# A change to a kernel

A Trainium2 kernel in raw Bass. Each change is traced through the code before it is run; then its result is given, and at the end why.

## The inputs

From the reference program:

~~~python
D_MODEL = 1024
BATCH = 1
SEQ = 1024
DEPTH = 1
DEC_BATCH = 8
DEC_SEQ = 1
PAST_LEN = 2048
PAGE_SIZE = 128
HEAD_DIM = 64
N_Q_HEADS = 8
N_KV_HEADS = 2
GQA_GROUP = N_Q_HEADS // N_KV_HEADS
ATTN_WIDTH = N_Q_HEADS * HEAD_DIM
KV_WIDTH = N_KV_HEADS * HEAD_DIM
WINDOW = 128
ROT_DIM = HEAD_DIM // 4
ROPE_THETA = 500000.0
N_REC_HEADS = 4
REC_DK = 128
REC_DV = 128
REC_WIDTH = N_REC_HEADS * REC_DK
REC_VWIDTH = N_REC_HEADS * REC_DV
REC_CHUNK = 64
MIX_WIDTH = ATTN_WIDTH + REC_VWIDTH
IN_SIZES = (ATTN_WIDTH, KV_WIDTH, KV_WIDTH, REC_WIDTH, REC_WIDTH, REC_VWIDTH, REC_VWIDTH)
IN_WIDTH = sum(IN_SIZES)
SPLIT_POINTS = tuple(int(s) for s in np.cumsum(IN_SIZES)[:-1])
D_FF = -(-8 * D_MODEL // (3 * 256)) * 256
EPS = 1e-6
kernel_name = 'hymba_swa_sink_hgrn2_decode_step'
F32 = jnp.float32
_drawn_inputs = setup_inputs
def setup_inputs(seed: int = 0) -> dict:
    key = jax.random.key(seed)
    ks = jax.random.split(key, 20)
    w_keep = min(WINDOW, PAST_LEN)
    nrm = jax.random.normal
    return {
        'x_prompt': nrm(ks[0], (BATCH, SEQ, D_MODEL), F32),
        'x_sample': nrm(ks[1], (DEC_BATCH, DEC_SEQ, D_MODEL), F32),
        'cache_k_win': nrm(ks[2], (DEPTH, DEC_BATCH, w_keep, N_KV_HEADS, HEAD_DIM), F32),
        'cache_v_win': nrm(ks[3], (DEPTH, DEC_BATCH, w_keep, N_KV_HEADS, HEAD_DIM), F32),
        'state_hgrn': 0.5 * nrm(ks[4], (DEPTH, DEC_BATCH, N_REC_HEADS, REC_DK, REC_DV), F32),
        'w_in': nrm(ks[5], (DEPTH, D_MODEL, IN_WIDTH), F32) * D_MODEL ** -0.5,
        'w_out': nrm(ks[6], (DEPTH, MIX_WIDTH, D_MODEL), F32) * MIX_WIDTH ** -0.5,
        'w_gate': nrm(ks[7], (DEPTH, D_MODEL, D_FF), F32) * D_MODEL ** -0.5,
        'w_up': nrm(ks[8], (DEPTH, D_MODEL, D_FF), F32) * D_MODEL ** -0.5,
        'w_down': nrm(ks[9], (DEPTH, D_FF, D_MODEL), F32) * D_FF ** -0.5,
        'norm_pre_mix': 1.0 + 0.02 * nrm(ks[10], (DEPTH, D_MODEL), F32),
        'norm_post_mix': 1.0 + 0.02 * nrm(ks[11], (DEPTH, D_MODEL), F32),
        'norm_pre_ffn': 1.0 + 0.02 * nrm(ks[12], (DEPTH, D_MODEL), F32),
        'norm_post_ffn': 1.0 + 0.02 * nrm(ks[13], (DEPTH, D_MODEL), F32),
        'attn_sinks': nrm(ks[14], (DEPTH, N_Q_HEADS), F32),
        'rec_lb': 0.5 * nrm(ks[15], (DEPTH + 1, REC_WIDTH), F32),
        'rec_out_norm': 1.0 + 0.02 * nrm(ks[16], (DEPTH, N_REC_HEADS, REC_DV), F32),
    }
def setup_inputs(seed=0):
    import zlib
    import numpy as np
    out = dict(_drawn_inputs(seed))
    spreads = {}
    factors = {'norm_post_mix': 3.39,
     'norm_pre_ffn': 3.478,
     'norm_post_ffn': 4.751,
     'attn_sinks': 3.609,
     'rec_out_norm': 3.352}
    for name, (base, spread) in spreads.items():
        noise = np.random.default_rng([zlib.crc32(name.encode()), seed]).standard_normal(out[name].shape)
        drawn = base * np.exp(spread * noise) if base else spread * noise
        out[name] = __import__('jax').numpy.asarray(drawn.astype(out[name].dtype))
    for name, factor in factors.items():
        out[name] = (out[name] * factor).astype(out[name].dtype)
    return out
~~~

## The kernel

This version passes the check below. Parts that the changes do not touch are left out, as marked.

~~~python
import math
import numpy as np
import concourse.bass as bass
from concourse import mybir
F32 = mybir.dt.float32
F32R = mybir.dt.float32r
U8 = mybir.dt.uint8
ALU = mybir.AluOpType
ACT = mybir.ActivationFunctionType
AX = mybir.AxisListType
P = 128
DM = 1024
SEQ, DECB = 1024, 8
ROWS = SEQ + DECB
KT = DM // P
HD, NQ, NKV = 64, 8, 2
GRP = NQ // NKV
WIN = 128
# ... lines 19 to 21 left out
CH = 3
# ... lines 23 to 32 left out
NEG = -1.0e30
# ... lines 34 to 45 left out
RG = 3
# ... lines 47 to 60 left out
HALF = ROWS // 2
OSLOTS = QUADS * NOUT
HALVES = FT // 2
EARLY = 8
NEED_MIX = (2, 4, 6, 6)
DR, DH = 4, 4
# ... lines 67 to 77 left out
COPY_AT = {v: n + 1 for n, v in enumerate(COPIED)}
# ... lines 79 to 81 left out
ADD_AT = {v: n + 1 for n, v in enumerate(ADDED)}
# ... lines 83 to 86 left out
PIX = {v: n for n, v in enumerate(PRODS)}
# ... lines 88 to 90 left out
JIX = {v: n for n, v in enumerate(JOBS)}
# ... lines 92 to 103 left out
    earlier = [v for v in JOBS[:n] if ring(v) == ring(job)]
# ... lines 105 to 113 left out
READ_AT = {v: n + 1 for n, v in enumerate(READS)}
PIECES = ("11", "22", "12", "21")
GATE_AT = {v: n + 1 for n, v in enumerate(v for v in READS if v[0] in PIECES and v[1] % 2 == 0)}
HIDDEN_AT = {v: n + 1 for n, v in enumerate(v for v in READS if v[0] in PIECES and v[1] % 2)}
# ... lines 118 to 136 left out
PRE_MIX, POST_MIX, PRE_FFN, POST_FFN = range(4)
def rows_of(i):
    return (P * i, P if i < NBLK else DECB)
def shape_constants():
    ident = np.eye(P, dtype=np.float32)
    half = ROT // 2
    q = WIN + np.arange(WIN)[:, None]
    k = np.arange(2 * WIN)[None, :]
    band = (k <= q) & (q - k < WIN)
    amask = np.where(band, 0.0, NEG).astype(np.float32)
# ... lines 147 to 152 left out
    cos, sin = np.ones((P, ROWS), np.float32), np.zeros((P, ROWS), np.float32)
    for b in range(0, P, HD):
        for d in range(ROT):
            cos[b + d], sin[b + d] = np.cos(ang[d % half]), np.sin(ang[d % half]) * (-1 if d < half else 1)
    return {"c_ident": ident, "c_amask": amask, "c_lmask": lmask, "c_cos": cos, "c_sin": sin}
def build(nc, t_in, t_out):
    base = (nc.sbuf_base + 31) // 32 * 32
    end = nc.sbuf_top // 32 * 32
    def at(name, shape, dt, offset):
        size = math.prod(shape[1:]) * (1 if dt == U8 else 4)
        assert offset + size <= end, (name, offset + size - end)
        return nc.alloc_sbuf_tensor_at(name, shape, dt, offset=offset), (offset + size + 31) // 32 * 32
    o = base
    act_hi, o = at("act_hi", [P, KT, ROWS], F32R, o)
    act_lo, o = at("act_lo", [P, KT, ROWS], F32R, o)
    at_mix = o
    mix, o = at("mix", [P, KT, ROWS], F32, o)
# ... lines 170 to 182 left out
    orow = small("orow", [P, 2, HD])
# ... lines 184 to 207 left out
    sinkc = small("sinkc", [DECB * NQ, 1])
    sst = small("sst", [P, 8])
    lmask, o = at("lmask", [P, LEVELS, P], U8, o)
# ... lines 211 to 217 stand in the diff
    r_q, o = at("r_q", [P, ROWS], F32, o)
    r_f, o = at("r_f", [P, ROWS], F32, o)
    at_th = o
    th, o = at("th", [P, 2, CW], F32, o)
    r0, o = at("r0", [P, ROWS], F32, o)
    at_att = o
    sm, o = at("sm", [P, 2, 2 * WIN], F32, o)
    prob, o = at("prob", [P, 2, 2 * WIN], F32, o)
    pt, o = at("pt", [P, 4, P], F32, o)
    amask, o = at("amask", [P, 2 * WIN], F32, o)
# ... lines 228 to 237 left out
    cos, oo = at("cos", [P, ROWS], F32, at_krow)
    sin, oo = at("sin", [P, ROWS], F32, oo)
    kwin, oo = at("kwin", [P, P], F32, at_krow - 2 * 4096)
    kn_s, _ = at("kn_s", [DECB, P], F32, oo)
    lmask32, oo = at("lmask32", [P, LEVELS, P], F32, at_krow - 4096 + 32)
    assert oo <= at_krow
    xr = [at(f"xr{i}", [P, DM], F32, offset)[0] for i, offset in enumerate((at_hq, at_hg, at_hg + 4096))]
# ... lines 245 to 251 stand in the diff
        return mix[:, k, cols(c)]
    vs, oo = at("vs", [P, DECB, P], F32, at_att)
    px, oo = at("px", [DECB * NQ, P], F32, oo)
# ... lines 255 to 260 left out
    ib, _ = at("ib", [P, DECB, P], F32, region + 8256)
# ... lines 262 to 267 left out
    s4_hi, _ = at("s4_hi", [P, 4, HALF], F32R, at_s4)
    mix_r, _ = at("mix_r", [P, KT, ROWS], F32R, at_mix)
# ... lines 270 to 280 left out
    e_buf, _ = at("e_buf", [P, HALF], F32, o)
# ... lines 282 to 285 left out
    f_buf, _ = at("f_buf", [P, 512], F32, at_sqs + piece_bytes)
    v1s = [at(f"v1_{i}", [P, HALF], F32, offset)[0] for i, offset in enumerate(v1_at)]
    rawx, _ = at("rawx", [P, 2, KT, P], F32, at_z1 + 4 * piece_bytes)
# ... lines 289 to 297 left out
    p_late, _ = at("p_late", [P, HALF], F32, v1_at[6])
    p_pq, _ = at("p_pq", [P, HALF], F32, at_pq)
    p_z2, _ = at("p_z2", [P, HALF], F32, at_z2)
# ... lines 301 to 310 left out
    a_ring, _ = at("a_ring", [P, DH, 2, HALF], F32R, region)
    b_ring = [(w_hi[:, (2 + n) % 4, 0:4].rearrange("p k n -> p (k n)"), w_lo[:, (2 + n) % 4, 0:4].rearrange("p k n -> p (k n)"))
              for n in range(DH)]
    act_hi32, _ = at("act_hi32", [P, KT, ROWS], F32, base)
    act_lo32, _ = at("act_lo32", [P, KT, ROWS], F32, base + 4 * KT * ROWS)
# ... lines 316 to 323 left out
    t_lo, _ = at("t_lo", [P, HALVES, 512], F32R, at_rawx + 2 * 4096)
# ... lines 325 to 330 left out
    def a_first(m):
        return (slice(None), m, slice(HALF, ROWS)) if m < 8 else (slice(None), m - 8, slice(0, HALF))
# ... lines 333 to 341 left out
    h_d = nc.dram_tensor("h_scratch", (FT, P, ROWS), F32).ap()
    hs_d = nc.dram_tensor("h_sums", (len(SUMS), HALVES, P, HALF), F32).ap()
    td_d = nc.dram_tensor("w_sums", (len(WSUMS), HALVES, P, 512), F32).ap()
    pair = [nc.alloc_psum_tensor(f"pair{i}", [P, 2, 512], F32) for i in range(4)]
    bank = [pair[i // 2][:, i % 2, :] for i in range(8)]
# ... lines 347 to 352 stand in the diff
    def state(c):
        return states[:, c - 1, :]
    def x_rows(i):
# ... lines 356 to 358 left out
    def sem(name):
        if name not in sems:
            sems[name] = nc.alloc_semaphore(name)
        return sems[name]
    w_in = t_in["w_in"][0]
    w_out = t_in["w_out"][0]
    def cols(c):
        return slice(CW * c, CW * c + CW)
    def quad(j):
        return slice(QW * (QUADS - 1 - j), QW * (QUADS - j))
    def half_rows(ij):
        return slice(HALF, ROWS) if ij[0] == "1" else slice(0, HALF)
    def ffn_tile(m, ij):
        return m + HALVES * (ij[1] == "2")
    def stored(m, ij, sums=False):
# ... lines 374 to 378 left out
    def pieces_stored(engine):
        for m in (HALVES - 2, HALVES - 1):
            for ij in PIECES:
                engine.wait_ge(sem(f"h_out{m % 2}_{ij}"), stored(m, ij, True))
# ... lines 383 to 398 left out
    def weight_parts(n):
        dst = raw[:, n % 2]
        if n < NIN:
            kind, m = TILES[n]
            if kind == "q":
                return [(dst[:, :, HD * g:HD * g + HD],
                         w_in[:, CQ + HD * (m + GRP * g):CQ + HD * (m + GRP * g) + HD].rearrange("(k p) n -> p k n", p=P))
                        for g in range(NKV)]
# ... lines 407 to 409 left out
        part = [(dst[HD * g:HD * g + HD, 0:4, :],
                 w_out[HD * GRP * g:HD * GRP * (g + 1), c:c + P].rearrange("(t p) n -> p t n", p=HD)) for g in range(NKV)]
# ... lines 412 to 414 left out
    for n in range(N12):
        slot_total[n % 2] += 16 * len(weight_parts(n))
        raw_count.append(slot_total[n % 2])
# ... lines 418 to 424 left out
    def split_at(tick):
        out = [n for n, t in ((4, 19), (5, 21), (NIN, 118), (NIN + 1, 121), (NIN + 2, 124), (NIN + 3, 126), (NIN + 4, 128),
                              (NIN + 5, 130)) if t == tick]
        if tick % 6 == 1 and 6 <= tick // 6 + 2 < NIN:
            out.append(tick // 6 + 2)
# ... lines 430 to 437 left out
    def slot_tiles(slot):
        return [NIN + 6 + k for k, v in enumerate((1, 3)) if v == slot]
    def early_weights(slot):
        return [("X", q) for q, v in enumerate((28, 29)) if v == slot]
# ... lines 442 to 444 left out
    def attention_steps(tick):
        d = tick - AT0
        out = []
        if d % 2 == 0:
            for step, i in (("PT", d // 2 - 1), ("OT", d // 2 - 2), ("S", d // 2)):
                if 0 <= i < NITEM:
                    out.append((step, i))
        else:
            for step, i in (("PV", (d - 3) // 2), ("Q", (d + 1) // 2)):
                if 0 <= i < NITEM:
                    out.append((step, i))
        return out
    def recurrence_steps(tick):
# ... lines 458 to 472 stand in the diff
        return {"rq": r_q, "rf": r_f, "rg": r_f if m else r_i}[kind][:, cols(c)]
# ... lines 474 to 484 stand in the diff
        out = []
        d = tick - SA0
        out += [(s,) for s, v in (("ks_t", 0), ("s_score", 2), ("s_turn", 4), ("s_back", 6), ("s_out", 7)) if d == v]
# ... lines 488 to 525 left out
    for v, (p, m) in enumerate(STEPS):
        landed[a_slot(v)[1]] += 16
        a_count.append(landed[a_slot(v)[1]])
        landed[B_SEM[v % DR]] += 16 * {"M5": 2, "M6": 0}.get(p, 1)
        b_count.append(landed[B_SEM[v % DR]])
# ... lines 531 to 538 left out
    def block_rows(b):
        r = (HALF if b < 2 else 0) + QW * (b % 2)
        return slice(r, r + QW)
# ... lines 542 to 548 left out
    def _(sp):
# ... lines 550 to 554 left out
        def load_x(c, k0, k1):
            sp.dma_start(mix[:, k0:k1, cols(c)], chunk_major(c)[:, k0:k1, :]).then_inc(sem(f"x0_in{c}" if c else f"fw_in{k0 // 2}"), 16)
# ... lines 557 to 572 left out
        sp.wait_ge(sem("pool_set"), 2)
        for dst, src in ((cos, t_in["c_cos"]), (sin, t_in["c_sin"])):
            for b in range(0, P, HD):
# ... lines 576 to 580 left out
        for dst, src in ((amask[:], t_in["c_amask"]), (lmask32[:], t_in["c_lmask"]),
# ... lines 582 to 589 left out
        for tick in range(TICKS):
# ... lines 591 to 595 left out
            if tick == 30:
                sp.wait_ge(sem("v_rows"), 3)
                sp.dma_start(t_out["v_p"].rearrange("o b w n d -> (o b w) (n d)"), vrow[:, NBLK - 1, :]).then_inc(sem("stored"), 16)
                for new, out in ((kn_s[:, :], "k_s"), (vrow[0:DECB, NBLK, :], "v_s")):
                    sp.dma_start(t_out[out][0, :, WIN - 1].rearrange("b n d -> b (n d)"), new).then_inc(sem("stored"), 16)
            if tick == 34:
                for cache, out in (("cache_k_win", "k_s"), ("cache_v_win", "v_s")):
                    sp.dma_start(t_out[out][0, :, 0:WIN - 1].rearrange("b w n d -> b (w n d)"),
                                 t_in[cache][0, :, 1:WIN].rearrange("b w n d -> b (w n d)")).then_inc(sem("win_out"), 16)
# ... lines 605 to 672 left out
        def store_h(m, ij):
            sp.wait_ge(sem("hid"), HIDDEN_AT[ij, 2 * m + 1])
            sp.dma_start(h_d[ffn_tile(m, ij)][:, half_rows(ij)], piece(m, ij)).then_inc(sem(f"h_out{m % 2}_{ij}"), 16)
# ... lines 676 to 698 left out
        def load_a(v):
# ... lines 700 to 715 left out
            else:
# ... lines 717 to 720 left out
                else:
                    ij = {"M1": "22", "M2": "22", "M5": "12", "M6": "21", "M7": "11"}[p]
                    sp.wait_ge(sem(f"h_out{m % 2}_{ij}"), stored(m, ij, True))
# ... lines 724 to 754 left out
        def store_sums(m):
            order = ((("M6", "21"), ("M5", "12"), ("M1", "22"), ("M2", "e"), ("M7", "e")) if m < EARLY // 2 else
                     (("M1", "e"), ("M6", "21"), ("M5", "12"), ("M2", "22"), ("M7", "11")))
            for n, (p, ij) in enumerate(order):
# ... lines 759 to 762 left out
                else:
                    sp.dma_start(dst, piece(m, ij)).then_inc(sem(f"h_out{m % 2}_{ij}"), 16)
# ... lines 765 to 772 left out
        def store_quarters(m):
            for n, (p, x) in enumerate((("M1", f_buf[:]), ("M4", w_quarter[2]), ("M6", w_quarter[1]), ("M7", w_quarter[3]),
# ... lines 775 to 804 left out
                store_sums(HALVES - 1)
        sp.wait_ge(sem("y_out"), 16 * 12)
    @blk.gpsimd
# ... lines 808 to 817 stand in the diff
            for step in recurrence_steps(tick):
                if step[0] == "prep":
                    h = step[1]
# ... lines 821 to 829 left out
            for step in sample_steps(tick):
                if step[0] == "ks_t":
                    pool.wait_ge(sem("at_out"), NITEM)
                    pool.memset(qp[:], 0.0).then_inc(sem("pool_set"), 1)
# ... lines 834 to 890 left out
        for k in range(0, KT, 2):
            add_to_x2(1, k, slice(HALF, ROWS))
# ... lines 893 to 896 left out
    def _(act):
        def copy(out, in_):
            return act.activation(out, in_, ACT.Copy)
        def weight_hi(n):
# ... lines 901 to 911 left out
            copy(hi, raw[:, n % 2]).then_inc(sem("w_hi_done"), 1)
# ... lines 913 to 915 left out
        def first_high(c, ks):
            if c:
                act.wait_ge(sem(f"x0_in{c}"), 16)
            for k in ks:
                if c == 0 and k % 2 == 0:
                    act.wait_ge(sem(f"fw_in{k // 2}"), 16)
                act.activation(act_hi[:, k, cols(c)], x_tile(k, c), ACT.Copy, scale=gain[:, PRE_MIX, k:k + 1]).then_inc(sem("n_hi"), 1)
# ... lines 923 to 928 left out
        def row_spread(g):
            r = P * RG * g
            w = min(P * RG, ROWS - r)
            act.wait_ge(sem("r_bc"), g + 1)
            copy(r0[:, r:r + w], bank[7][:, 0:w]).then_inc(sem("r0_done"), 1)
# ... lines 934 to 960 left out
        def mix_high(i):
# ... lines 962 to 964 left out
            copy(act_hi[:, 0:4, cols(c)], mix[:, 0:4, cols(c)]).then_inc(sem("mix_hi"), 1)
            act.wait_ge(sem("th_read"), units_before(SILU, UNITS - CH + i + 1))
            if c == CH - 1:
                act.wait_ge(sem("mix_done"), 1)
            copy(act_hi[:, 4:8, cols(c)], mix[:, 4:8, cols(c)]).then_inc(sem("mix_hi"), 1)
        for tick in range(TICKS):
# ... lines 971 to 981 left out
            for n in split_at(tick):
                weight_hi(n)
            for step in rot_steps(tick):
# ... lines 985 to 996 stand in the diff
                    if n == 4:
                        copy(vrow[:, b0:b0 + 4, :], BR.rearrange("p (b d) -> p b d", b=4)).then_inc(sem("v_rows"), 1)
                    else:
                        copy(vrow[0:DECB, b0, :], BR[0:DECB, 0:P]).then_inc(sem("v_rows"), 1)
                if step[0] == "kw":
                    act.wait_ge(sem("kw_mm"), 1)
                    copy(kn_s[:, :], BR[0:DECB, P:2 * P])
                    copy(kc_s[:], kraw[:, SEQ:ROWS]).then_inc(sem("kc_saved"), 1)
                    copy(kwin[:], BR[:, 0:P]).then_inc(sem("kw_out"), 1)
            for step, i in attention_steps(tick):
                t, j, e = i // NBLK, i % NBLK, i % 2
                k0 = WIN if j == 0 else 0
                if step == "Q":
# ... lines 1010 to 1012 left out
                    copy(q_hi[:, e, :], mix[:, t, P * j:P * j + P]).then_inc(sem("q_high"), 1)
                elif step == "S":
                    act.wait_ge(sem("at_max"), i + 1)
                    if i:
                        act.wait_ge(sem("at_pt"), i)
                    for g in range(NKV):
                        act.activation(prob[:, g, k0:], sm[:, g, k0:], ACT.Exp, bias=negm[:, e, g:g + 1], scale=SCALE,
                                       accum_out=den[:, e, g:g + 1])
                    act.activation(esk[:, e, :], tsum[:, e, :], ACT.Exp).then_inc(sem("at_exp"), 1)
                elif step == "PT":
# ... lines 1023 to 1028 left out
                    copy(pv[:, :, kb:, :], bv[:, :, kb:, :]).then_inc(sem("at_ptc"), 1)
                elif step == "OT":
                    act.wait_ge(sem("at_ot"), i + 1)
                    copy(mix[:, t, P * j:P * j + P], BO[:, P:2 * P]).then_inc(sem("at_out"), 1)
            for step in recurrence_steps(tick):
                h = step[1]
                if step[0] in ("ita", "itb"):
                    a = step[0] == "itb"
                    act.wait_ge(sem("i_turned"), 2 * h + a + 1)
# ... lines 1038 to 1044 stand in the diff
                    act.wait_ge(sem("k_turned"), 2 * h + a + 1)
                    copy(krow[:, 4 * a:4 * a + 4, :], BR.rearrange("p (b d) -> p b d", b=4)).then_inc(sem("k_rows"), 1)
                if step[0] == "o":
                    act.wait_ge(sem("o_mm"), h + 1)
                    for c in range(NBLK):
                        ins = act.activation(ast[:, c, :], BL[c // 4][:, P * (c % 4):P * (c % 4) + P], ACT.Square,
                                             accum_out=oss[:, c:c + 1])
                    ins.then_inc(sem("o_ss"), 1)
                    root(ostd[:], oss[:], 1.0 / (4 * RD), "o_ss", h + 1).then_inc(sem("o_std"), 1)
            for step in sample_steps(tick):
                if step[0] == "ks_t":
                    act.wait_ge(sem("win_k"), 16)
                    act.wait_ge(sem("kc_saved"), 1)
                    copy(kst[:, :, 0], kc_s[:]).then_inc(sem("ks_cols"), 1)
                if step[0] == "s_score":
                    act.wait_ge(sem("s_mm"), 1)
                    copy(stx[:], BO[:, 0:DECB * NQ]).then_inc(sem("s_act"), 1)
# ... lines 1062 to 1066 left out
                if step[0] == "s_back":
                    act.wait_ge(sem("s_mm"), 3)
                    copy(ptx[:], BP[:, 0:DECB * NQ]).then_inc(sem("s_act"), 1)
# ... lines 1070 to 1074 left out
            if tick % 2:
                unit_read(tick // 2)
                if tick // 2 >= UNITS - CH:
                    mix_high(tick // 2 - (UNITS - CH))
        def down_hi(v):
            if v < FULL:
                act.wait_ge(sem(B_SEM[v % DR]), b_count[v])
                act.wait_ge(*b_free(v))
                copy(b_ring[v % DH][0], b_in[v % DR]).then_inc(sem("d_hi_done"), 1)
            if v in TURN_AT:
                t = TURN_AT[v]
                act.wait_ge(sem(B_SEM[(AT["M5"] + t) % DR]), b_count[AT["M5"] + t])
                copy(t_hi(t), t_in32[:, t])
# ... lines 1088 to 1090 left out
            copy(a_tile(v, 0), slot).then_inc(sem("h_hi_done"), 1)
        def y_copy(p):
            dst = {"M3": "12", "M1": "11", "M4": "21"}.get(p)
            for mt in range(4):
                act.wait_ge(sem("acc_mm"), 4 * DOWN.index(p) + mt + 1)
                out = y_tile(dst, mt) if dst else y_tmp[:, mt]
                copy(two(out), dpair(mt)[:, :, 0:QW]).then_inc(sem("y_cp"), 1)
# ... lines 1098 to 1110 left out
        def job_high(job):
# ... lines 1112 to 1126 left out
            copy(w_hi[:, (2 + ring(job)) % 4, 0:k], src).then_inc(sem("wf_hi"), 1)
# ... lines 1128 to 1140 left out
        def h2_high(j, h):
# ... lines 1142 to 1144 left out
            copy(act_hi[:, 4 * h:4 * h + 4, quad(j)], mix[:, 4 * h:4 * h + 4, quad(j)]).then_inc(sem("h2_hi"), 1)
        def sum_high(which):
            for i in range(2):
# ... lines 1148 to 1153 left out
                copy(dst, src).then_inc(sem("s_high"), 1)
# ... lines 1155 to 1180 left out
        def copy_v1(n, q):
# ... lines 1182 to 1189 left out
            copy(two(v1(q)), pair[psum_pair(n)][:, :, 0:QW]).then_inc(sem("v1_copy"), 1)
# ... lines 1191 to 1258 left out
    def _(pe):
        def products(out, weights, c, lo, hi, first=False):
            for k in range(lo, hi):
                if first:
                    pe.wait_ge(sem("n_lo"), KT * c + k + 1)
                for s, (a, b) in enumerate(((weights[0], act_hi), (weights[0], act_lo), (weights[1], act_hi))):
                    mm = pe.matmul(out, a[:, k, :], b[:, k, cols(c)], start=(k == 0 and s == 0), stop=(k == KT - 1 and s == 2))
            return mm
        def keep_warm(n):
            for _ in range(n):
                pe.matmul(BR[:, 0:P], ones[:], ones[:], start=True, stop=True)
        br_free = None
        def take_br(sem_name, value):
            nonlocal br_free
            if br_free is not None:
                pe.wait_ge(sem(br_free[0]), br_free[1])
            br_free = (sem_name, value)
# ... lines 1276 to 1291 left out
        for tick in range(TICKS):
# ... lines 1293 to 1302 left out
            mm = products(unit_bank(u), w_tiles(n), c, 4 * half, 4 * half + 4, u < LEAD * CH and u % LEAD == 0)
            if half:
                mm.then_inc(sem("unit"), 1)
            for step in rot_steps(tick):
                if step[0] == "vt":
                    b0, nb = V_GROUPS[step[1]]
                    pe.wait_ge(sem("unit_act"), unit_index("v", 0, 1 if step[1] == 0 else 2) + 2)
                    take_br("v_rows", step[1] + 1)
                    for b in range(nb):
                        r, w = rows_of(b0 + b)
                        mm = pe.transpose(BR[0:w, P * b:P * b + P], vt[:, r:r + w], ident[:])
                    mm.then_inc(sem("v_turned"), 1)
                if step[0] == "kw":
                    pe.wait_ge(sem("rope"), ROPE_UNITS.index(unit_index("k", 0, 2)) + 1)
                    take_br("kw_out", 1)
                    for (r, w), c in ((rows_of(NBLK - 1), 0), (rows_of(NBLK), P)):
                        mm = pe.transpose(BR[0:w, c:c + P], kraw[:, r:r + w], ident[:])
                    mm.then_inc(sem("kw_mm"), 1)
            for step, i in attention_steps(tick):
                t, j, e = i // NBLK, i % NBLK, i % 2
                kbs = (1,) if j == 0 else (0, 1)
                if step == "S":
                    pe.wait_ge(sem("k_low"), (P * (j + 1) - 1) // CW + 1)
# ... lines 1326 to 1335 stand in the diff
                    if i:
                        pe.wait_ge(sem("at_ptc"), i)
                    for g in range(NKV):
# ... lines 1339 to 1341 left out
                elif step == "PV":
# ... lines 1343 to 1346 left out
                    for g in range(NKV):
                        for kb in kbs:
                            mm = pe.matmul(BO[:, HD * g:HD * g + HD], pt[:, 2 * g + kb, :], vrow[:, j - 1 + kb, HD * g:HD * g + HD],
# ... lines 1350 to 1354 left out
            for step in recurrence_steps(tick):
                h = step[1]
                if step[0] in ("ita", "itb"):
# ... lines 1358 to 1360 left out
                    take_br("i_rows", 2 * h + a + 1)
                    for b in range(4):
                        c = 4 * a + b
                        mm = pe.transpose(BR[:, P * b:P * b + P], r_i[:, P * c:P * c + P], ident[:])
# ... lines 1365 to 1386 left out
                if step[0] in ("kta", "ktb"):
                    a = step[0] == "ktb"
                    pe.wait_ge(sem("hq_step"), LEVELS * (h + 1))
                    take_br("k_rows", 2 * h + a + 1)
                    for b in range(4):
                        c = 4 * a + b
                        mm = pe.transpose(BR[:, P * b:P * b + P], hk[:, P * c:P * c + P], ident[:])
# ... lines 1394 to 1409 left out
                if step[0] == "ot":
# ... lines 1411 to 1462 left out
        def out_products(slot, lo, hi):
            w = w_tiles(NIN + slot % NOUT)
            for k in range(lo, hi):
                for s, (a, b) in enumerate(((w[0], act_hi), (w[0], act_lo), (w[1], act_hi))):
# ... lines 1467 to 1531 left out
        def down(v, mt, s):
            p, m = STEPS[v]
            cut = slice(P * mt, P * mt + P)
# ... lines 1535 to 1538 left out
            for n, (b, a) in enumerate(((bh, ah), (bh, al), (bl, ah))):
# ... lines 1540 to 1589 left out
    def _(dve):
        chain = [0]
        def then(ins):
            chain[0] += 1
            ins.then_inc(sem("dve_chain"), 1)
# ... lines 1595 to 1597 left out
        def weight_lo(n):
            hi, lo = w_tiles(n)
            dve.wait_ge(sem("w_hi_done"), n + 1)
            dve.tensor_tensor(lo, raw[:, n % 2], hi.bitcast(F32), ALU.subtract).then_inc(sem("w_split"), 1)
        def first_low(c, ks):
            for k in ks:
                dve.wait_ge(sem("n_hi"), KT * c + k + 1)
                dve.scalar_tensor_tensor(out=act_lo[:, k, cols(c)], in0=x_tile(k, c), scalar=gain[:, PRE_MIX, k:k + 1],
                                         in1=act_hi[:, k, cols(c)].bitcast(F32), op0=ALU.mult, op1=ALU.subtract).then_inc(sem("n_lo"), 1)
        def row_diag(g):
# ... lines 1608 to 1613 left out
            for i in range(RG):
                ins = dve.tensor_scalar(diag[:, i, :], ident[:], rstd[:, RG * g + i:RG * g + i + 1], None, ALU.mult)
            ins.then_inc(sem("r_diag"), 1)
        def row_angles(g):
            r = slice(P * RG * g, min(P * RG * (g + 1), ROWS))
# ... lines 1619 to 1634 left out
        def lower_bound():
            dve.wait_ge(sem("const_in"), NCONST)
            then(dve.tensor_tensor(lbt[:, 4, :], lbl[:, 0, :], lbl[:, 1, :], ALU.max))
            dve.tensor_tensor(lbt[:, 0, :], lbl[:, 0, :], lbt[:, 4, :], ALU.subtract)
            dve.tensor_tensor(lbt[:, 1, :], lbl[:, 1, :], lbt[:, 4, :], ALU.subtract).then_inc(sem("lb_in"), 1)
# ... lines 1640 to 1647 left out
        def rope(u):
            kind, m, c = unit_of(u)
            r = ROPE_UNITS.index(u)
            x = kraw[:, cols(c)] if kind == "k" else mix[:, m, cols(c)]
# ... lines 1652 to 1654 left out
            dve.tensor_tensor(x, unit_bank(u), cos[:, cols(c)], ALU.mult)
            dve.stream_shuffle(tmp, unit_bank(u), ROT_MASK).then_inc(sem("unit_act"), 1)
            dve.wait_ge(sem("unit_act"), u + 1)
            then(dve.tensor_tensor(tmp, tmp, sin[:, cols(c)], ALU.mult))
# ... lines 1659 to 1669 stand in the diff
            dve.wait_ge(sem("unit"), u + 1)
            if kind in ROPE:
                rope(u)
# ... lines 1673 to 1691 left out
            dst = {"v": vt, "ri": r_i}[kind][:, cols(c)] if kind in ("v", "ri") else gate_input(u)
            dve.tensor_tensor(dst, unit_bank(u), r0[:, cols(c)], ALU.mult).then_inc(sem("unit_act"), 1)
            if kind == "ri" and c == CH - 1:
                dve.wait_ge(sem("unit_act"), u + 1)
                dve.tensor_copy(i_s[:, m, :], r_i[:, SEQ:ROWS]).then_inc(sem("s_saved"), 1)
        def unit_finish(u):
# ... lines 1698 to 1703 left out
            if kind == "rf":
                dve.tensor_scalar(z, th[:, s % 2, :], f_scale[:, m:m + 1], f_shift[:, m:m + 1], ALU.mult, ALU.add).then_inc(sem("th_read"), 1)
                if c == CH - 1:
                    dve.wait_ge(sem("th_read"), s + 1)
                    dve.tensor_copy(f_s[:, m, :], r_f[:, SEQ:ROWS]).then_inc(sem("f_done"), 1)
                    dve.tensor_scalar(k_s[:, m, :], r_f[:, SEQ:ROWS], -1.0, 1.0, ALU.mult, ALU.add).then_inc(sem("ks_saved"), 1)
            elif kind == "rq":
                dve.scalar_tensor_tensor(out=z, in0=th[:, s % 2, :], scalar=1.0, in1=z, op0=ALU.add, op1=ALU.mult)\
                    .then_inc(sem("th_read"), 1)
                if c == CH - 1:
                    dve.wait_ge(sem("th_read"), s + 1)
                    then(dve.tensor_copy(q_s[:, m, :], r_q[:, SEQ:ROWS]))
            else:
                w = CW if c < CH - 1 else CW - DECB
# ... lines 1718 to 1720 left out
                if c == CH - 1:
# ... lines 1722 to 1735 left out
        def mix_low(i):
            c = BACK[i]
            for kk in range(2):
                dve.wait_ge(sem("mix_hi"), 2 * i + kk + 1)
                dve.tensor_tensor(act_lo[:, 4 * kk:4 * kk + 4, cols(c)], mix[:, 4 * kk:4 * kk + 4, cols(c)],
                                  act_hi[:, 4 * kk:4 * kk + 4, cols(c)].bitcast(F32), ALU.subtract).then_inc(sem("mix_lo"), 1)
        for tick in range(TICKS):
# ... lines 1743 to 1753 left out
            for step in rot_steps(tick):
                if step[0] == "k_low":
                    keys_low(step[1])
            for step, i in attention_steps(tick):
                t, j, e = i // NBLK, i % NBLK, i % 2
                k0 = WIN if j == 0 else 0
                if step == "Q":
                    dve.wait_ge(sem("q_high"), i + 1)
                    dve.tensor_tensor(q_lo[:, e, :], mix[:, t, P * j:P * j + P], q_hi[:, e, :].bitcast(F32), ALU.subtract)\
                        .then_inc(sem("q_low"), 1)
                elif step == "S":
                    dve.wait_ge(sem("at_s"), i + 1)
# ... lines 1766 to 1772 stand in the diff
                                                  op0=ALU.mult, op1=ALU.min))
                    dve.tensor_tensor(tsum[:, e, :], sink[:, t:t + GRP + 1:GRP], negm[:, e, :], ALU.add).then_inc(sem("at_max"), 1)
                elif step == "PT":
# ... lines 1776 to 1778 left out
                elif step == "PV":
# ... lines 1780 to 1782 left out
                    dve.tensor_tensor(orow[:], BO[:, 0:P].rearrange("p (g d) -> p g d", g=2),
                                      bc(rden[:, e, :].unsqueeze(2), [P, 2, HD]), ALU.mult).then_inc(sem("at_or"), 1)
            if tick % 2 == 0 and 0 < tick // 2 <= UNITS - CH:
                unit_finish(tick // 2 - 1)
            for step in recurrence_steps(tick):
# ... lines 1788 to 1794 left out
                if step[0] == "diag":
# ... lines 1796 to 1800 left out
                    for a in range(2):
                        ins = dve.tensor_tensor(ast[:, 4 * a:4 * a + 4, :], BL[a].rearrange("p (b t) -> p b t", b=4),
                                                bc(ident[:].unsqueeze(1), [P, 4, P]), ALU.mult)
                    ins.then_inc(sem("diag_read"), 1)
                    dve.wait_ge(sem("diag_read"), h + 1)
                if step[0] == "level":
# ... lines 1807 to 1813 stand in the diff
                    mv = lmask[:, n, :].rearrange("p (b e s) -> p b e s", e=2, s=hs)[:, :, 1, :]
                    k = P - hs
                    dve.copy_predicated(av[0:k, :, :, 1, :], bc(mv[0:k].unsqueeze(1), [k, NBLK, nb, hs]),
                                        BL[n % 2][0:k, :].rearrange("p (c b s) -> p c b s", c=NBLK, s=hs)).then_inc(sem("level_read"), 1)
                    dve.wait_ge(sem("level_read"), LEVELS * h + n + 1)
                if step[0] == "u":
# ... lines 1820 to 1824 left out
                    for c in range(NBLK):
                        u_c = BL[c // 4][:, P * (c % 4):P * (c % 4) + P]
                        if c == 0:
                            ins = dve.tensor_copy(state(1), u_c)
                        else:
                            ins = dve.scalar_tensor_tensor(out=state(c + 1), in0=state(c), scalar=gl[:, c:c + 1],
                                                           in1=u_c, op0=ALU.mult, op1=ALU.add)
                        ins.then_inc(sem("chain"), 1)
                        dve.wait_ge(sem("chain"), NBLK * h + c + 1)
                if step[0] == "o":
# ... lines 1835 to 1837 left out
                    for a in range(2):
                        ins = dve.tensor_tensor(orn[:, 4 * P * a:4 * P * a + 4 * P].rearrange("p (b t) -> p b t", b=4),
                                                BL[a].rearrange("p (b t) -> p b t", b=4),
                                                bc(orstd[:, 4 * a:4 * a + 4].unsqueeze(2), [P, 4, P]), ALU.mult)
                    ins.then_inc(sem("o_norm"), 1)
                if step[0] == "ot":
                    for a in range(2):
                        dve.wait_ge(sem("o_turned"), 2 * h + a + 1)
                        dve.tensor_scalar(mix[:, 4 + h, 4 * P * a:4 * P * a + 4 * P], BL[a], rnorm[:, h:h + 1], None, ALU.mult)\
                            .then_inc(sem("o_cols"), 1)
# ... lines 1848 to 1854 stand in the diff
                                              mix[HD * g:HD * g + HD, 0:GRP, SEQ:ROWS])
                    ins.then_inc(sem("qp_done"), 1)
                if step[0] == "s_turn":
# ... lines 1858 to 1866 left out
                if step[0] == "s_out":
                    dve.wait_ge(sem("s_mm"), 4)
                    for g in range(NKV):
                        ov = BO[HD * g:HD * g + HD, 0:n].rearrange("p (b t) -> p t b", t=NQ)
                        ins = dve.tensor_copy(mix[HD * g:HD * g + HD, 0:GRP, SEQ:ROWS], ov[:, GRP * g:GRP * g + GRP, :])
                    ins.then_inc(sem("s_vec"), 1)
                if step[0] == "r_outer":
# ... lines 1874 to 1877 left out
                    for b in range(DECB):
                        ins = dve.scalar_tensor_tensor(out=st[:, b, :], in0=ib[:, b, :], scalar=k_s[:, h, b:b + 1], in1=st[:, b, :],
                                                       op0=ALU.mult, op1=ALU.add)
                    ins.then_inc(sem("s_state"), 1)
# ... lines 1882 to 1897 left out
            if tick % 2:
                unit_read(tick // 2)
                i = tick // 2 - (UNITS - CH)
                if i >= 0:
                    unit_finish(tick // 2)
                if i >= 0 and BACK[i] == CH - 1:
                    dve.tensor_tensor(mix[:, 4:8, SEQ:ROWS], o_s[:], g_s[:], ALU.mult).then_inc(sem("mix_done"), 1)
                if i >= 0:
                    mix_low(i)
        def job_low(job):
# ... lines 1908 to 1913 left out
            dve.tensor_tensor(w_lo[:, r, 0:k], src, w_hi[:, r, 0:k].bitcast(F32), ALU.subtract).then_inc(sem("wf_split"), 1)
        def weight_sums(name, q):
            a = raw_a(q)
            ra, rb = raws[a], raws[a + 1]
            if name == "T":
                dve.wait_ge(sem(f"fw_in{a}"), raw_loads(q, a))
                dve.wait_ge(sem(f"fw_in{a + 1}"), raw_loads(q, a + 1))
                then(dve.tensor_tensor(t12[:, 4:8], rb[:, 0:4], ra[:, 0:4], ALU.subtract))
                dve.tensor_tensor(t12[:, 0:4], rb[:, 4:8], t12[:, 4:8], ALU.subtract).then_inc(sem("wf_t"), 1)
            elif name == "T3":
                dve.tensor_tensor(rb[:, 0:4], rb[:, 4:8], rb[:, 0:4], ALU.subtract).then_inc(sem("wf_t"), 1)
            elif name == "T4":
                dve.wait_ge(sem("wf_t"), 3 * q + 2)
                dve.tensor_tensor(ra[:, 0:4], ra[:, 4:8], t12[:, 0:4], ALU.subtract).then_inc(sem("wf_t"), 1)
# ... lines 1928 to 1941 left out
        def new_h(j, h):
# ... lines 1943 to 1946 left out
            for k in range(4 * h, 4 * h + 4):
                x = mix[:, k, quad(j)]
                ins = dve.scalar_tensor_tensor(out=x, in0=x, scalar=gain[:, PRE_FFN, k:k + 1], in1=qinv[:], op0=ALU.mult, op1=ALU.mult)
            ins.then_inc(sem("h2_f"), 1)
        def h2_low(j, h):
            if j >= 2 and h == 0:
                return
            ks = slice(4 * h, 4 * h + 4)
            dve.wait_ge(sem("h2_hi"), 2 * j + h + 1 if j < 2 else 4 + j - 1)
            dve.tensor_tensor(act_lo[:, ks, quad(j)], mix[:, ks, quad(j)], act_hi[:, ks, quad(j)].bitcast(F32), ALU.subtract)\
                .then_inc(sem("h2_lo"), 1)
        def sum_rows(which, i):
# ... lines 1959 to 1961 left out
            dst, x, y, op = {1: (a22, a21, a22, ALU.add), 3: (a21, a11, a21, ALU.subtract),
                             2: (a11, a22, a11, ALU.subtract), 4: (a12, a12, a11, ALU.subtract)}[which]
# ... lines 1964 to 1971 left out
        def sum_low(which):
            for i in range(2):
                r = QW * (1 - i)
                rows, first = slice(r, r + QW), slice(HALF + r, HALF + r + QW)
# ... lines 1976 to 1980 left out
                dve.tensor_tensor(lo, src, hi.bitcast(F32), ALU.subtract).then_inc(sem("s_low"), 1)
# ... lines 1982 to 2010 left out
        def ffn_read(n, ij, q):
# ... lines 2012 to 2031 left out
            else:
                out = piece(m, ij)
                if m >= 2:
                    dve.wait_ge(sem(f"h_out{m % 2}_{ij}"), stored(m - 2, ij, ij != "11" or m - 2 >= EARLY // 2))
# ... lines 2036 to 2221 left out
~~~

## The check

Each version is built for the chip and then run in the instruction-level simulator with its race detector on. The run must end, and the outputs must be finite and agree with the reference within bounds. A version can fail by a data race, a semaphore race, a deadlock, NaN or inf, wrong values, a read of memory that it has not written, or a refusal by the build. The simulator fills memory that was never written with NaN and refuses most reads of bytes that still belong to an earlier tile.

## Change 1, to the kernel above

~~~diff
--- before.py
+++ after.py
@@ -211,7 +211,8 @@
     assert o - small_from <= 4096, o - small_from
     region = small_from + 4096
     o = region
-    k_hi, o = at("k_hi", [P, NKV, ROWS], F32R, o)
+    k_hi, _ = at("k_hi", [P, ROWS], F32R, o)
+    k_lo, o = at("k_lo", [P, ROWS], F32R, o + 4 * ROWS)
     vrow, o = at("vrow", [P, RT, P], F32, o)
     r_i, o = at("r_i", [P, ROWS], F32, o)
     at_rq = o
@@ -245,7 +246,6 @@
     diag, oo = at("diag", [P, RG, P], F32, at_th)
     kraw = r_f
     vt = r_q
-    k_lo, _ = at("k_lo", [P, NKV, ROWS], F32R, at_mix + 6 * 4 * ROWS)
     q_hi, oo = at("q_hi", [P, 2, P], F32R, at_mix + 5 * 4 * ROWS)
     q_lo, _ = at("q_lo", [P, 2, P], F32R, oo)
     def x_tile(k, c):
@@ -347,6 +347,7 @@
     J = [bank[0], bank[1]]
     BS, BP, BO, BR = bank[2], bank[3], bank[4], bank[5]
     BL = [bank[6], bank[7]]
+    BSG = [BS, BR]
     JB = [bank[n] for n in FIRST_BANKS]
     def unit_bank(u):
         return (JB[u] if u < len(JB) else J[u % 2])[:, 0:CW]
@@ -458,15 +459,15 @@
         out = []
         for h in range(NREC):
             d = tick - (HG0 + HGS * h)
-            if d in (-4, -1):
-                out.append(("it" + "ab"[d == -1], h))
+            if d in (-4, -2):
+                out.append(("it" + "ab"[d == -2], h))
             if d == -1:
                 out.append(("prep", h))
             if d == 0:
                 out.append(("diag", h))
             if 1 <= d <= LEVELS:
                 out.append(("level", h, d - 1))
-            out += [(s, h) for s, v in (("kta", 9), ("ktb", 10), ("u", 11), ("o", 13), ("ot", 16)) if d == v]
+            out += [(s, h) for s, v in (("kta", 8), ("ktb", 10), ("u", 11), ("o", 13), ("ot", 16)) if d == v]
         return out
     def gate_input(u):
         kind, m, c = unit_of(u)
@@ -474,11 +475,11 @@
     ROPE_UNITS = [u for u in range(UNITS) if unit_of(u)[0] in ROPE]
     def rot_steps(tick):
         out = []
-        out += [("vt", n) for n, t in enumerate((17, 22, 24)) if t == tick]
+        out += [("vt", n) for n, t in enumerate((17, 23, 25)) if t == tick]
         for c in range(CH):
             done = 2 * unit_index("k", 0, c) + 3
             out += [("k_high", c)] * (tick == done + 1) + [("k_low", c)] * (tick == done + 2)
-        if tick == 26:
+        if tick == 27:
             out.append(("kw", 0))
         return out
     def sample_steps(tick):
@@ -808,10 +809,6 @@
     def _(pool):
         pool.memset(cos[:], 1.0).then_inc(sem("pool_set"), 1)
         pool.memset(sin[:], 0.0).then_inc(sem("pool_set"), 1)
-        pool.memset(k_hi[:].bitcast(F32), 0.0).then_inc(sem("pool_set"), 1)
-        for c in range(CH):
-            pool.wait_ge(sem("n_lo"), KT * (c + 1))
-            pool.memset(k_lo[:, :, cols(c)].bitcast(F32), 0.0).then_inc(sem("pool_set"), 1)
         pool.wait_ge(sem("const_in"), NCONST)
         pool.tensor_copy(lmask[:], lmask32[:]).then_inc(sem("pool_set"), 1)
         for tick in range(TICKS):
@@ -985,12 +982,7 @@
                 if step[0] == "k_high":
                     c = step[1]
                     act.wait_ge(sem("rope"), ROPE_UNITS.index(unit_index("k", 0, c)) + 1)
-                    if c == 0:
-                        act.wait_ge(sem("pool_set"), 3)
-                    for g in range(NKV):
-                        h = slice(HD * g, HD * g + HD)
-                        ins = copy(k_hi[h, g, cols(c)], kraw[h, cols(c)])
-                    ins.then_inc(sem("k_high"), 1)
+                    copy(k_hi[:, cols(c)], kraw[:, cols(c)]).then_inc(sem("k_high"), 1)
                 if step[0] == "vt":
                     act.wait_ge(sem("v_turned"), step[1] + 1)
                     b0, n = V_GROUPS[step[1]]
@@ -1038,7 +1030,7 @@
                     if h and not a:
                         act.wait_ge(sem("o_mm"), h)
                     if h == 0 and not a:
-                        act.wait_ge(sem("pool_set"), 4 + CH)
+                        act.wait_ge(sem("pool_set"), 3)
                     copy(irow[:, 4 * a:4 * a + 4, :], BR.rearrange("p (b d) -> p b d", b=4)).then_inc(sem("i_rows"), 1)
                 if step[0] in ("kta", "ktb"):
                     a = step[0] == "ktb"
@@ -1326,10 +1318,12 @@
                     pe.wait_ge(sem("q_low"), i + 1)
                     if i:
                         pe.wait_ge(sem("at_max"), i)
-                    out = BS.rearrange("p (g k) -> p g k", g=2)
+                    take_br("at_max", i + 1)
                     k0 = WIN if j == 0 else 0
                     for n, (a, b) in enumerate(((q_hi, k_hi), (q_hi, k_lo), (q_lo, k_hi))):
-                        mm = pe.matmul(out[:, :, k0:], a[:, e, :], b[:, :, P * (j - 1) + k0:P * (j + 1)], start=(n == 0), stop=(n == 2))
+                        for g in range(NKV):
+                            h = slice(HD * g, HD * g + HD)
+                            mm = pe.matmul(BSG[g][:, k0:2 * WIN], a[h, e, :], b[h, P * (j - 1) + k0:P * (j + 1)], start=(n == 0), stop=(n == 2))
                     mm.then_inc(sem("at_s"), 1)
                 elif step == "PT":
                     pe.wait_ge(sem("at_exp"), i + 1)
@@ -1659,11 +1653,7 @@
             dve.tensor_tensor(x, x, tmp, ALU.add).then_inc(sem("rope"), 1)
         def keys_low(c):
             dve.wait_ge(sem("k_high"), c + 1)
-            dve.wait_ge(sem("pool_set"), 4 + c)
-            for g in range(NKV):
-                h = slice(HD * g, HD * g + HD)
-                ins = dve.tensor_tensor(k_lo[h, g, cols(c)], kraw[h, cols(c)], k_hi[h, g, cols(c)].bitcast(F32), ALU.subtract)
-            ins.then_inc(sem("k_low"), 1)
+            dve.tensor_tensor(k_lo[:, cols(c)], kraw[:, cols(c)], k_hi[:, cols(c)].bitcast(F32), ALU.subtract).then_inc(sem("k_low"), 1)
         sm_rope = hk
         def unit_read(u):
             kind, m, c = unit_of(u)
@@ -1766,7 +1756,7 @@
                     if i:
                         dve.wait_ge(sem("at_exp"), i)
                     for g in range(NKV):
-                        ins = dve.tensor_tensor_reduce(sm[:, g, k0:], BS[:, 2 * WIN * g + k0:2 * WIN * (g + 1)], amask[:, k0:],
+                        ins = dve.tensor_tensor_reduce(sm[:, g, k0:], BSG[g][:, k0:2 * WIN], amask[:, k0:],
                                                        1.0, -3.0e38, ALU.add, ALU.max, mx[:, e, g:g + 1])
                     then(ins)
                     then(dve.scalar_tensor_tensor(out=negm[:, e, :], in0=mx[:, e, :], scalar=-SCALE, in1=nsink[:, t:t + GRP + 1:GRP],
@@ -1807,7 +1797,7 @@
                     n = step[2]
                     dve.wait_ge(sem("level_mm"), LEVELS * h + n + 1)
                     if n == 0 and h == 0:
-                        dve.wait_ge(sem("pool_set"), 4 + CH)
+                        dve.wait_ge(sem("pool_set"), 3)
                     decay(h, n)
                     nb, hs = P // (2 << n), 1 << n
                     av = ast[:].rearrange("p c (b e s) -> p c b e s", e=2, s=hs)
@@ -1848,7 +1838,7 @@
             for step in sample_steps(tick):
                 n = DECB * NQ
                 if step[0] == "ks_t":
-                    dve.wait_ge(sem("pool_set"), 5 + CH)
+                    dve.wait_ge(sem("pool_set"), 4)
                     dve.wait_ge(sem("at_out"), NITEM)
                     for g in range(NKV):
                         ins = dve.tensor_copy(qp[HD * g:HD * g + HD, :, GRP * g:GRP * g + GRP].rearrange("p b t -> p t b"),
~~~

### Trace

1. Hunks in order.
 - `k_hi` becomes `[P, ROWS]`, and `k_lo` moves to `o + 4 * ROWS`. The old `k_lo` over mix tiles 6 and 7 goes.
 - `BSG = [BS, BR]` names banks 2 and 5.
 - `itb` moves from d=-1 to -2, and `kta` from 9 to 8.
 - `vt` ticks become 17, 23, 25, and `kw` becomes 27.
 - Pool loses its `k_hi` memset, three `n_lo` waits and three `k_lo` memsets.
 - `k_high` becomes one copy. ACT's `irow` wait becomes `pool_set` 3.
 - PE S calls `take_br("at_max", i + 1)` and issues six matmuls per item, with 64 rows each.
 - `keys_low` becomes one subtraction.
 - DVE's reduce reads `BSG[g]`, and its `pool_set` waits become 3 and 4.

2. Space. The old `k_hi` was 2 * 1032 * 4 = 8256 bytes. The new `k_hi` is 4128 = 129 * 32 bytes, so `o + 4 * ROWS` is aligned and touches its end exactly. `k_lo` ends at region + 8256 = 258 * 32. `vrow` and all later buffers keep their offsets, and `ib` at `region + 8256` still starts just past the keys. The footprint is unchanged.

3. Does some early tensor own the new `k_lo` bytes? They were the second half of the old `k_hi`, which Pool cleared at its start with no wait, so they were already free of early work in the passing version. Later users of `region` had to follow the last S read of `k_hi`. The last S now reads both halves in one run of PE instructions with its completion on `at_s`, so an order after S covers `k_lo` too.

4. Are the keys written before they are read without the memsets? The old zeros sat in the other head's rows, which a 128-row contraction read. The new read is `a[h, e, :]`, `b[h, ...]` with h = 0:64 or 64:128, so no padding is read. ACT writes all 128 partitions of `k_hi[:, cols(c)]`, and DVE writes `k_lo` after `k_high` reaches c + 1. For j=0, columns 0:128 need c=0, and `(127)//344+1` = 1. For j=3 the wait is 511//344+1 = 2. For j=7 it is 1023//344+1 = 3. Seeing `k_low` also covers `k_high`. `ROWS` = 3 * 344, so every column has a writer. That closes.

5. Shapes and arithmetic. For j=0, k0=128, the moving slice is 0:128 and the output is 128:256. For j=1 the slice is 0:256 and the output 0:256. Both are below 512 fp32 columns. Output rows are queries and columns are keys, so head g's scores lie in `BSG[g][:, k0:256]`, as the reduce reads. The dropped terms were products with zero, so values stay. Both operands start at partition 0 or 64, matching row tiles that the Trainium skill's TensorE page allows.

6. Do two row tiles write one PSUM bank? The PSUM page says that different row tiles writing one bank at once collide. Here g=0 (rows 0-63) always writes `BS` and g=1 (rows 64-127) always writes `BR`: the sequence is bank 2, 5, 2, 5, 2, 5. Each has `start` at n=0 in its own bank, so neither clears the other's written-bits. The same page says that matmuls complete in program order, so `at_s` on the last one covers both banks.

7. Is `BR` free at S? `take_br` waits for the previous holder's release and then records `at_max`, i+1. DVE increments `at_max` in `tsum`, after both reduces and the chained `negm` operation. The next transpose into `BR` waits for that value; the next S waits for it on `BS` as well. A transpose between two S steps releases through `v_rows`, `kw_out`, `i_rows` or `k_rows`, incremented by ACT's last read of `BR`. Each such read comes before the increment: in the `kw` step, `kn_s` is copied before `kwin`, which carries `kw_out`.

8. Can the added waits form a cycle? S is at even d. The moved transposes go from 22, 24, 26 to 23, 25, 27, and `itb` and `kta` move by one so that all their offsets are even relative to HG0. This fits S on even ticks and transposes on odd ones, though the starting constants are left out. Trace tick 23: PE waits for the `at_max` of S at tick 22, and DVE produces it from `at_s` of that tick and `at_exp` of an earlier S. Tick 24's S waits for `v_rows` 2, which ACT gives in tick 23 after `v_turned`. Neither needs a later PE instruction in the printed code. The kw turn at 27 waits for S at 26, and S at 28 waits for `kw_out`, copied by ACT in 27. No cycle appears.

9. Does the later `vt` starve PV? Group 0 stays at tick 17. PV of item 4 is the first to need block 4 and runs at AT0 + 11. If the passing code's first PV, at AT0 + 3, comes no earlier than tick 17, item 4 comes at 25 or later, after 23. The block for the decode rows is not read by PV, and SP asks for `v_rows` 3 only at tick 30. Waits before `r_f` is reused are left out.

10. Is `kta` too early? `hq_step` must reach `LEVELS * (h + 1)`. Levels occupy d = 1 to LEVELS, and the old offset 9 becomes 8, so with 128-wide blocks and seven halvings the last level is d=7. `kta` at 8 follows it. `krow` reuse is ordered because PE issued the previous head's `u` before these transposes and ACT waits for `k_turned`.

11. Is `itb` too early? It needs `r_i` columns to 1024, hence unit c=2. The wait line for that unit is left out. `ita` at -4 needs columns up to 512, thus c=1, and one unit takes two ticks, so c=2 is likely finished by -2. ACT's `irow` reuse wait is `o_mm` h, attached to `ita`, before either copy. Nothing printed contradicts this.

12. `pool_set` values. Formerly cos and sin gave 1 and 2, `k_hi` 3, `k_lo` 4 to 6, lmask 7 and qp 8. Now cos and sin give 1 and 2, lmask 3 and qp 4. ACT and DVE wait for 3 before overwriting or using lmask data, the sample step waits for 4, and SP's 2 still means cos and sin. Pool's lmask copy still waits for `const_in`. The removed `n_lo` waits protected mix tiles 6 and 7, which Pool no longer writes there. All printed counts agree.

13. `keep_warm` also writes `BR[:, 0:P]` without `take_br`. Its call sites and `FIRST_BANKS` are left out, so no clash with scores can be established.

14. Weighing: no printed line gives a failure. The riskiest new access is the second head's scores in `BR`, closed by `take_br("at_max", i + 1)` together with the reduce reading `BSG[g]` before `at_max`. The remaining doubt is a schedule cycle or an unprinted use of bank 5. The forecast is a pass.

Verdict before the run: it passes the check (chance of passing: 77 in 100).

### Result

The version passed the check. It also gave the right result on a Trainium2 chip.

## Why change 1 passed

A near version failed with a data race:

~~~text
PsumBankConflict: PSUM bank conflict (core 0): PE WRITE(pair1) and the earlier PE WRITE(pair1) both use PSUM bank 2, partitions 0-31, and nothing orders them: the earlier instruction is PE instruction #241 and engine PE is only synchronized with PE instructions through #204. PSUM collision: two Tensor Engine matmuls from different row tiles (stationary operands at SBUF partitions 0 and 64, tiling mode 64x128) write the same PSUM bank quadrant (partitions 0-127 and 0-127) without ordering. The PE array runs different row tiles of one tiling mode concurrently; on trn2 this is NRT error 1004 (PSUM_COLLISION) at 4 or more fp32 columns per matmul and silently wrong sums at 1-2 columns.
[cut]
~~~

From that version to this one (the hunks that bear on the fault; 3 others are left out):

~~~diff
--- before.py
+++ after.py
@@ -348,4 +348,5 @@
     BS, BP, BO, BR = bank[2], bank[3], bank[4], bank[5]
     BL = [bank[6], bank[7]]
+    BSG = [BS, BR]
     JB = [bank[n] for n in FIRST_BANKS]
     def unit_bank(u):
@@ -1318,10 +1319,10 @@
                     if i:
                         pe.wait_ge(sem("at_max"), i)
-                    out = BS.rearrange("p (g k) -> p g k", g=2)
+                    take_br("at_max", i + 1)
                     k0 = WIN if j == 0 else 0
                     for n, (a, b) in enumerate(((q_hi, k_hi), (q_hi, k_lo), (q_lo, k_hi))):
                         for g in range(NKV):
-                            mm = pe.matmul(out[:, g, k0:], a[HD * g:HD * g + HD, e, :], b[HD * g:HD * g + HD, P * (j - 1) + k0:P * (j + 1)],
-                                           start=(n == 0), stop=(n == 2))
+                            h = slice(HD * g, HD * g + HD)
+                            mm = pe.matmul(BSG[g][:, k0:2 * WIN], a[h, e, :], b[h, P * (j - 1) + k0:P * (j + 1)], start=(n == 0), stop=(n == 2))
                     mm.then_inc(sem("at_s"), 1)
                 elif step == "PT":
@@ -1756,5 +1757,5 @@
                         dve.wait_ge(sem("at_exp"), i)
                     for g in range(NKV):
-                        ins = dve.tensor_tensor_reduce(sm[:, g, k0:], BS[:, 2 * WIN * g + k0:2 * WIN * (g + 1)], amask[:, k0:],
+                        ins = dve.tensor_tensor_reduce(sm[:, g, k0:], BSG[g][:, k0:2 * WIN], amask[:, k0:],
                                                        1.0, -3.0e38, ALU.add, ALU.max, mx[:, e, g:g + 1])
                     then(ins)
~~~

The score matmul was one 128-row contraction per term, with the other head's rows zeroed by Pool. It is now two 64-row matmuls, `a[h, e, :]` with `b[h, ...]`, whose stationary operands start at partitions 0 and 64. These are different row tiles, and the PSUM page says that different row tiles must not write one bank at the same time. Issue order on PE does not separate them.

The near version wrote both heads into `out[:, g, k0:]`, two halves of `BS`. Its message names bank 2, stationary partitions 0 and 64 and tiling mode 64x128, which fits those lines; disjoint columns did not help. The passing version writes `BSG[g][:, k0:2 * WIN]`, so head 0 stays in bank 2 and head 1 in bank 5, and DVE reduces from the same banks.

Bank 5 is `BR`, which the transposes also use. `take_br("at_max", i + 1)` makes PE wait for the previous reader and makes the next transpose wait for `at_max`, raised after both reduces. The unpadded keys are sound because each matmul reads only its own head's 64 rows, all written by ACT and DVE. The deciding rule comes from the skill page and the message alike.

The trace in hindsight. The forecast was right. Step 6 decided it: it asked whether two row tiles write one bank, and closed it with the sequence bank 2, 5, 2, 5, 2, 5, the very difference that the near version's conflict exposes. Step 7 closed the sharing of `BR`. The run settles, for this schedule, the doubt about a cycle from the extra `take_br` waits in step 8, and the doubt in step 13 about `keep_warm`, for the simulator's checks. Steps 9, 10 and 11 leaned on left-out values: AT0, LEVELS and the wait line for unit c=2.

To carry over. When a full-row matmul is split into partial-row matmuls at different start partitions, check that each row tile writes its own PSUM bank, or that no two of them write the same PSUM bank quadrant without ordering, then check every other user of any bank that was added.
